# A change to a kernel

A Trainium2 kernel in raw Bass. Each change is traced through the code before it is run; then its result is given, and at the end why.

## The inputs

From the reference program:

~~~python
D_MODEL = 1024
BATCH = 1
SEQ = 512
DEPTH = 2
N_MIXERS = 2
SSM_GROUP = 16
SSM_GROUPS = D_MODEL // SSM_GROUP
SSM_STATE = 64
CONV_WIDTH = 3
FFN_HIDDEN = ((8 * D_MODEL + 3 * 256 - 1) // (3 * 256)) * 256
N_SSM_LAYERS = (DEPTH + 1) // 2
N_CONV_LAYERS = DEPTH // 2
RMS_EPS = 1e-6
DT_MIN = 1e-3
DT_MAX = 1e-1
N_ATTN_LAYERS = (DEPTH + 1) // 2
N_HGRN_LAYERS = DEPTH // 2
ATTN_HEAD_DIM = 64
ATTN_HEADS = D_MODEL // ATTN_HEAD_DIM
DILATED_PATTERNS = ((128, 1), (512, 4), (2048, 16))
N_GROUPS = len(DILATED_PATTERNS)
ROPE_THETA = 10000.0
HGRN_EXPAND = 128
HGRN_HEADS = D_MODEL // HGRN_EXPAND
HGRN_DK = HGRN_EXPAND
HGRN_DV = D_MODEL // HGRN_HEADS
HGRN_CHUNK = 64
D_FF = 4 * D_MODEL
LN_EPS = 1e-5
DEEPNORM_ALPHA = (2 * DEPTH) ** 0.25
DEEPNORM_BETA = (8 * DEPTH) ** -0.25
F32 = jnp.float32
_drawn_inputs = setup_inputs
def setup_inputs(seed=0):
    out = dict(first_inputs(seed))
    for name, value in second_inputs(seed + 1).items():
        if name != "x":
            out[name + "_2"] = value
    return out
def setup_inputs(seed=0):
    import zlib
    import numpy as np
    out = dict(_drawn_inputs(seed))
    spreads = {}
    factors = {'norm1_g': 4.498,
     'norm2_g': 6.319,
     'b_ada': 2.91,
     'ssm_a_re': 64.0,
     'ssm_a_im': 47.384,
     'ssm_log_step': 55.64,
     'ssm_b_re': 64.0,
     'ssm_b_im': 64.0,
     'ssm_c_re': 64.0,
     'ssm_c_im': 64.0,
     'final_g': 2.819,
     'hgrn_norm_g_2': 24.077,
     'lb_logits_2': 8.0}
    for name, (base, spread) in spreads.items():
        noise = np.random.default_rng([zlib.crc32(name.encode()), seed]).standard_normal(out[name].shape)
        drawn = base * np.exp(spread * noise) if base else spread * noise
        out[name] = __import__('jax').numpy.asarray(drawn.astype(out[name].dtype))
    for name, factor in factors.items():
        out[name] = (out[name] * factor).astype(out[name].dtype)
    return out
~~~

## The kernel

This version passes the check below. Parts that the changes do not touch are left out, as marked.

~~~python
import itertools
import math
from contextlib import ExitStack
import numpy as np
from concourse import mybir
from concourse.alu_op_type import AluOpType as ALU
F32 = mybir.dt.float32
F32R = mybir.dt.float32r
BF16 = mybir.dt.bfloat16
I32 = mybir.dt.int32
ACT = mybir.ActivationFunctionType
AX = mybir.AxisListType
P = 128
D = 1024
T = 512
KT = D // P
# ... lines 17 to 20 left out
CL = 8
NC_S5 = T // CL
# ... lines 23 to 25 left out
N_ADA_PE = 8
# ... lines 27 to 61 left out
    before = 0 if n == 1 else 10 + 12 * (n - 2)
# ... lines 63 to 67 left out
    before = 0 if n == 1 else 7 + 9 * (n - 2)
# ... lines 69 to 75 left out
def half_width(p):
    if P_CONV <= p < P_CONVO:
        return (4 * 384, 4 * 384)
    if P_ATTN <= p < P_ATTNO:
        return (4 * 384, 4 * 384)
    if P_HGRN <= p < P_HGRNO:
        return (2048, 2048) if p in (P_HGRN, P_HGRNO - 1) else (1024, 1024)
    if p in (P_FFN_A + 15, P_FFN_A + 16, P_FFN_B + 15, P_FFN_B + 16):
        return (2048, 1024)
    return (2048, 2048)
def build(nc, xT, xU, cT, cC, adap, adaw, bada, norms, s5a, s5bc, s5d, wstream, convw, lnp, hgn, lbl,
          rot, masks, hmask, consts, jsel, gsel, out):
    with ExitStack() as ctx:
        masks = masks.bitcast(BF16)
        def sem(name):
            return ctx.enter_context(nc.semaphore(name))
# ... lines 92 to 96 left out
        MODS = sb("MODS", [P, 96])
        NRM = sb("NRM", [P, 5, KT])
# ... lines 99 to 105 left out
        Rn = sb("Rn", [P, T])
# ... lines 107 to 112 left out
        PS = ctx.enter_context(nc.psum_tensor("PS", [P, 8, 512], F32))
# ... lines 114 to 116 left out
        etmp = sb("etmp", [P, 2, 8, 4, 16], c=s5)
# ... lines 118 to 121 left out
        AB_U = sb("AB_U", [P, 8, 16], c=s5)
        S5A = sb("S5A", [P, 3, 32], c=s5)
        BM = sb("BM", [P, 2, 64], c=s5)
        prmi = sb("prmi", [P, 32], I32, c=s5)
        XU = sb("XU", [P, 64, NC_S5], c=s5)
# ... lines 127 to 129 left out
        bada_s = sb("bada_s", [P, 48], c=s5)
# ... lines 131 to 133 left out
        PH = sb("PH", [P, 7, 32], c=s5)
# ... lines 135 to 137 left out
        ABg = sb("ABg", [P, 8, 16], c=s5)
        JS = sb("JS", [1, 8, P], c=s5)
        prm = sb("prm", [P, 24, 32], c=s5)
        AP_ = sb("AP_", [P, 2, 9, 32], c=s5)
        QP = sb("QP", [P, 2, 8, 32], c=s5)
        AB_f = sb("AB_f", [P, 2, KT], c=s5)
# ... lines 144 to 195 left out
        Hr = (Rn, HS1)
# ... lines 197 to 205 left out
        cv.close()
        consts_in = sem("consts_in")
        s5a_in, bc_in, c_in, cst_in = sem("s5a_in"), sem("bc_in"), sem("c_in"), sem("cst_in")
# ... lines 209 to 215 stand in the diff
        ada2_used, c2_in, c2_act = sem("ada2_used"), sem("c2_in"), sem("c2_act")
        split_h = sem("split_h")
        split_l = sem("split_l")
# ... lines 219 to 237 left out
        class Order:
            def __init__(self, eng, s):
                self.eng, self.s, self.n = eng, s, 0
            def step(self, ins):
                ins.then_inc(self.s, 1)
                self.n += 1
            def sync(self):
                self.eng.wait_ge(self.s, self.n)
            def link(self, ins):
                self.step(ins)
                self.sync()
        s5_s = {n: sem("s5_" + n) for n in (
            "fir", "mods", "cact", "ab", "sel", "rn", "ru", "abu", "tab", "e", "f", "tr", "ftc", "kx", "kf", "inc",
            "xin", "inter", "yi", "y", "gh", "gl", "xr", "us", "xu", "u", "f1", "row", "col", "rnp", "bb", "nc", "prm_a", "prm_v")}
# ... lines 252 to 314 left out
            "gl")}
        block = ctx.enter_context(nc.Block())
        def by_class(a):
# ... lines 318 to 323 stand in the diff
            return a.rearrange("p (r n) -> p n r", r=4)[:, 64 * h:64 * h + 64, :]
        def class_columns(a, h):
            return a.rearrange("p (r n) -> p r n", r=4)[:, :, 64 * h:64 * h + 64]
# ... lines 327 to 330 left out
        def _(sp):
            sp.dma_start(S5A[:, :, :], s5a).then_inc(s5a_in, 16)
            sp.dma_start(cs[:, :], cC).then_inc(c_in, 16)
            sp.dma_start(X[:, :, :], xT).then_inc(x_in, 16)
            sp.dma_start(cst[:, 0:3 * P], consts[:, :]).then_inc(cst_in, 16)
            for a in range(2):
                sp.dma_start(raw[:, a, :], adap[a]).then_inc(raw_in[a], 16)
            sp.dma_start(BC[:, :, :, :], s5bc).then_inc(bc_in, 16)
            for i in range(4):
                sp.dma_start(ada_land[i][:, :], adap[2 + i]).then_inc(land_in[i], 16)
            for dst, src in ((BM[:, :, :], hmask[:, 4 * P + T:].rearrange("p (x n) -> p x n", x=2)), (NRM[:, :, :], norms), (bada_s[:, :], bada[:, 0:48]),
                             (S5D[:, :], s5d), (GS[:, :], gsel), (JS[:, :, :], jsel)):
                sp.dma_start(dst, src).then_inc(consts_in, 16)
# ... lines 344 to 350 stand in the diff
                for h in range(2):
                    if isinstance(p, int) and p == 0:
                        sp.wait_ge(ada_pe, N_ADA_PE - 1 + h)
                    else:
                        sp.wait_ge(split_l, 2 * p - 1 + h)
                    sp.dma_start(raw[:, h, 0:widths[h]], wstream[p][:, h * HALF:h * HALF + widths[h]]).then_inc(raw_in[h], 16)
            def load_run(first, end):
                with sp.Fori(0, end - first) as i:
                    load(first + i, half_width(first))
            def load_swiglu(first):
                load_run(first, first + 15)
                load(first + 15, half_width(first + 15))
                load(first + 16, half_width(first + 16))
            load(0, half_width(0))
# ... lines 365 to 371 left out
            sp.wait_ge(hid_l, HID["C"])
            for dst, src in ((ROT[:, :, :], rot[:, :, :]), (MK[:, :, :], masks[:, :, :])):
                sp.dma_start(dst, src).then_inc(late_in, 16)
            load_run(P_ATTN + 2, P_ATTNO)
            load_run(P_ATTNO, P_FFN_C + 2)
            sp.wait_ge(nm_x, tiles_done(5, 7, 1))
            for dst, src in ((HM[:, :, :], hmask[:, 0:4 * P].rearrange("p (r k) -> p r k", r=4)), (RST[:, :], hmask[:, 4 * P:4 * P + T])):
                sp.dma_start(dst, src).then_inc(late_in, 16)
# ... lines 380 to 383 left out
            sp.wait_ge(nm_l, normed_done(8, 7, 0))
            sp.dma_start(out[:, :, half(0)], X[:, :, half(0)]).then_inc(out_done, 16)
            for k in range(0, KT, 2):
                sp.wait_ge(nm_l, normed_done(8, k + 1, 1))
                sp.dma_start(out[:, k:k + 2, half(1)], X[:, k:k + 2, half(1)]).then_inc(out_done, 16)
            sp.wait_ge(out_done, 16 * 5)
        @block.tensor
        def _(pe):
# ... lines 392 to 403 left out
            pe.wait_ge(cst_in, 16)
            for k in range(KT):
                pe.wait_ge(nm_sq, k + 1)
# ... lines 407 to 412 stand in the diff
                else:
                    pe.wait_ge(raw_in[k % 2], 16 if k < 2 else 32)
                    w = raw[:, k % 2, :]
                for a in range(4):
                    last = mm(PS[32 * a:32 * a + 32, 3, :], csb[:, k, :], w[:, a * T:(a + 1) * T], start=k == 0, stop=k == KT - 1, skip_group_check=True)
                last.then_inc(ada_pe, 1)
            pe.wait_ge(s5_s["row"], 1)
# ... lines 420 to 431 stand in the diff
                    pe.wait_ge(s5_s["ftc"], 2 * t + c)
                for i in range(4):
                    last = nc.tensor.transpose(PS[:, 1, i * P:(i + 1) * P], Ft[:, t % 2, c, i, :, :].rearrange("p j h -> p (j h)"), ident)
                last.then_inc(s5_s["tr"], 1)
            def s5_lags(t):
# ... lines 437 to 441 left out
                for c in range(2):
                    for e in range(2):
                        r = slice(64 * e, 64 * e + 64)
# ... lines 445 to 468 left out
            mm(PS[:, 5, P:2 * P], GS[:, 0:P], ABg[:, :, :].rearrange("p g a -> p (g a)"), start=True, stop=True).then_inc(s5_s["sel"], 1)
            pe.wait_ge(s5_s["abu"], 1)
            s5_increments(0)
            for t in range(KT):
# ... lines 473 to 479 left out
                if t:
                    pe.wait_ge(s5_s["yi"], t)
# ... lines 482 to 500 left out
                pe.wait_ge(s5_s["yi"], t + 1)
# ... lines 502 to 930 left out
        def _(act):
            o = Order(act, a_ord)
            A = nc.scalar.activation
            def squares(n, ks, h=None):
                c = slice(0, T) if h is None else half(h)
                for k in ks:
                    if n:
                        act.wait_ge(nm_x, tiles_done(n, k, h))
                    if n == 0 and k >= 2:
                        act.wait_ge(nm_mm, k - 1)
                    if n and k < 2:
                        act.wait_ge(nm_mm, 8 + 2 * (n - 1))
                    if n and k >= 3:
                        act.wait_ge(nm_sa, square_adds_done(n, k - 2, h))
                    A(SQA if n and k == 0 else sq[:, k % 2, c], X[:, k, c], ACT.Square).then_inc(nm_sq, 1)
            def rsqrt_estimate(n, h):
# ... lines 947 to 949 left out
                A(Rn[:, c], nv[:, 1, c], ACT.Exp, scale=-0.5).then_inc(nm_r0, 1)
# ... lines 951 to 968 left out
            def normed(n, h, ks, shift):
                c = half(h)
                for k in ks:
# ... lines 972 to 976 left out
                    if n < 8:
                        A(Hh[:, k, c], t, ACT.Identity, bias=shift(k)).then_inc(nm_h, 1)
                    if n in LN_INDEX:
                        A(X[:, k, c], t, ACT.Identity, bias=shift(k)).then_inc(nm_xb if n < 8 else nm_l, 1)
            def norm(n, shift=None):
# ... lines 982 to 988 left out
                squares(n, (4, 5), 1)
                normed(n, 0, (2, 3), shift)
                squares(n, (6, 7), 1)
# ... lines 992 to 998 left out
                normed(n, 1, range(KT), shift)
                if n in LN_INDEX and n < 8:
# ... lines 1001 to 1014 stand in the diff
            A(yv[:, :], PS[:, 5, :], ACT.Square).then_inc(nm_r0, 1)
            act.wait_ge(bc_in, 16)
            nc.scalar.mul(nC[:, :, :, :], BC[:, 2:4, :, :], -1.0).then_inc(s5_s["nc"], 1)
            act.wait_ge(s5_s["prm_v"], 2)
            nc.scalar.copy(RHO[:, :, 1:], prm[:, 12, :].rearrange("p (i o) -> p i o", o=1).broadcast_to([P, 32, NC_S5 - 1])).then_inc(rho_done, 1)
            act.wait_ge(s5_s["rn"], 1)
            nc.scalar.copy(PS[:, 2, :], Rn[:, :]).then_inc(s5_s["rnp"], 1)
            act.wait_ge(ada_pe, N_ADA_PE)
# ... lines 1023 to 1030 left out
                    act.wait_ge(s5_s["kx"], t - 1)
                nc.scalar.copy(Bb[:, t % 2].rearrange("p c (i h) -> p c i h", i=4), Ft[:, t % 2, :, :, 0, :]).then_inc(s5_s["bb"], 1)
            def s5_u(t):
# ... lines 1034 to 1039 stand in the diff
                last.then_inc(s5_s["u"], 1)
            s5_ft(0)
            s5_uu(0)
            s5_u(0)
            s5_uu(1)
            for t in range(KT):
# ... lines 1046 to 1050 left out
                nc.scalar.copy(Yi[:, :, :, :].rearrange("p j g h -> p g j h"),
                               PS[:, 5, :].rearrange("p (g j h) -> p g j h", g=4, j=8)).then_inc(s5_s["yi"], 1)
# ... lines 1053 to 1062 left out
            for j in range(4):
# ... lines 1064 to 1079 left out
                if j < 3:
                    act.wait_ge(hid_t, 2 * j + 2)
                    act.sem_inc(free_act, 1)
# ... lines 1083 to 1098 left out
            act.sem_inc(free_act, 1)
# ... lines 1100 to 1105 left out
            def act_free(n_hid_t):
                act.wait_ge(hid_t, n_hid_t)
                act.sem_inc(free_act, 1)
# ... lines 1109 to 1123 left out
            def down_pair(p):
                ahead(p)
                act.sem_inc(free_act, 1)
# ... lines 1127 to 1165 left out
            def attn_exp(un, r):
                for h in range(2):
                    act.wait_ge(at_s["max"], 8 * un + 2 * r + h + 1)
                    j = 2 * (r % 2) + h
                    A(Pr[h][:, :], Pr[h][:, :], ACT.Exp, bias=sm[:, 0, j:j + 1], scale=-1.0, accum_out=sm[:, 1, j:j + 1]).then_inc(at_s["p"], 1)
# ... lines 1171 to 1187 left out
            def attn_v0(un):
                for i, lo, hi in ((9, 0, 4), (10, 4, 6)):
                    act.wait_ge(at_s["v0x"], 2 * un + i - 8)
                    nc.scalar.copy(V0[:, lo:hi, :].rearrange("p j e -> p (j e)"), PS[:, attn_bank(un, i), 0:(hi - lo) * P]).then_inc(at_s["v0"], 1)
            for un in range(8):
                p = P_ATTN + 3 * un
                for i in range(9):
                    if i == 0:
                        if un:
                            attn_v12(un - 1, 8)
                            attn_v0(un - 1)
                            act.sem_inc(free_act, 3)
# ... lines 1200 to 1214 left out
            act.sem_inc(free_act, 2)
# ... lines 1216 to 1222 left out
            act.sem_inc(free_act, 1)
            act.sem_inc(free_act, 1)
# ... lines 1225 to 1306 left out
            act.sem_inc(free_act, P_HGRNO - P_HGRN)
            hg_core(3, P_HGRNO + 1, None)
            act.sem_inc(free_act, 1)
# ... lines 1310 to 1314 left out
        def _(dve):
            o = Order(dve, v_ord)
            V_ = nc.vector
            TT, TS, STT = V_.tensor_tensor, V_.tensor_scalar, V_.scalar_tensor_tensor
            link, step, sync = o.link, o.step, o.sync
            def low(p, widths):
                s = p % 2
                for h in range(2):
                    dve.wait_ge(split_h, 2 * p + h + 1)
                    w = w_high(p, h, widths[h]).bitcast(F32)
                    TT(w_low(p, h, widths[h]), raw[:, h, 0:widths[h]], w, ALU.subtract).then_inc(split_l, 1)
            def low_half(p, h):
                dve.wait_ge(split_h, 2 * p + h + 1)
                w = half_width(p)[h]
                TT(w_low(p, h, w), raw[:, h, 0:w], w_high(p, h, w).bitcast(F32), ALU.subtract).then_inc(split_l, 1)
            def ahead(p):
                if p + 1 < N_PAIRS:
                    low(p + 1, half_width(p + 1))
            def newton(r, v, a, b):
                link(TT(a, r, r, ALU.mult))
                link(STT(b, a, -0.5, v, ALU.mult, ALU.mult))
# ... lines 1336 to 1384 stand in the diff
            step(V_.memset(RHO[:, :, 0:1], 0.0))
            step(V_.memset(CS[:, 0, :, 0:1], 1.0))
            step(V_.memset(Xin[:, :, :, 0:1], 0.0))
            link(V_.memset(CS[:, 1, :, 0:1], 0.0))
# ... lines 1389 to 1392 left out
            link(TS(rot_s[:, 1], SH[:, :, :], -2.0, 1.0, ALU.mult, ALU.add))
            ar, ai = AP_[:, 0, :, :], AP_[:, 1, :, :]
            step(V_.memset(ar[:, 0, :], 1.0))
# ... lines 1396 to 1425 stand in the diff
                def both(a):
                    return a.rearrange("p (o i) c -> p o i c", o=1).broadcast_to([P, 2, w, n])
                y = rot_s[:, :, k + 1, lo:hi].rearrange("p x (i o) -> p x i o", o=1).broadcast_to([P, 2, w, n])
                p0 = PS[:, 6:8, :].rearrange("p b n -> p (b n)")[:, 0:2 * w * n].rearrange("p (x i c) -> p x i c", x=2, i=w)
                p1 = ct[:, 0:2 * w * n].rearrange("p (x i c) -> p x i c", x=2, i=w)
                step(TT(p0, both(CS[:, 0, lo:hi, 0:n]), y, ALU.mult))
                link(TT(p1, both(CS[:, 1, lo:hi, 0:n]), y, ALU.mult))
                step(TT(CS[:, 0, lo:hi, n:2 * n], p0[:, 1], p1[:, 0], ALU.subtract))
                link(TT(CS[:, 1, lo:hi, n:2 * n], p0[:, 0], p1[:, 1], ALU.add))
            dve.wait_ge(nm_mm, 8)
            TS(PS[:, 7, :], PS[:, 7, :], RMS_EPS, None, ALU.add).then_inc(nm_v, 1)
# ... lines 1437 to 1439 left out
            link(STT(yv[:, :], yv[:, :], -0.5, PS[:, 7, :], ALU.mult, ALU.mult))
            STT(Rn[:, :], yv[:, :], 1.5, PS[:, 5, :], ALU.add, ALU.mult).then_inc(s5_s["rn"], 1)
            dve.wait_ge(s5_s["rn"], 1)
            def s5_u(t):
                if t >= 2:
                    dve.wait_ge(s5_s["fir"], t - 1)
                STT(u_s[:, t % 2, :], X[:, t, :], AB_f[:, 0, t:t + 1], PS[:, 2, :], ALU.mult, ALU.mult).then_inc(s5_s["xr"], 1)
# ... lines 1447 to 1452 stand in the diff
                dve.wait_ge(s5_s["kx"], t + 1)
                if t:
                    dve.wait_ge(s5_s["fir"], t)
                link(TT(Kf[:, :, :], PS[:, 3, :].rearrange("p (l n) -> p l n", l=8), BM[:, 0:1, :].broadcast_to([P, 8, 64]), ALU.mult))
                STT(Kf[:, 0, :], BM[:, 1, :], S5D[:, t:t + 1], Kf[:, 0, :], ALU.mult, ALU.add).then_inc(s5_s["kf"], 1)
            def s5_f1(t):
# ... lines 1459 to 1466 stand in the diff
                TT(Ft[:, b, 1], p0, p1, ALU.add).then_inc(s5_s["f1"], 1)
                dve.wait_ge(s5_s["f1"], t + 1)
            fl = "p i c -> p (i c)"
            def s5_states(t):
                def twice(a):
                    return a.rearrange("p (o n) -> p o n", o=1).broadcast_to([P, 2, 4 * NC_S5])
# ... lines 1473 to 1476 left out
                step(TT(Q, S, co, ALU.mult))
                step(TT(rt[:, :, :], S, si, ALU.mult))
                sync()
                step(TT(Q[:, 0], Q[:, 0], rt[:, 1], ALU.add))
                step(TT(Q[:, 1], Q[:, 1], rt[:, 0], ALU.subtract))
                sync()
                for c in range(2):
                    step(V_.tensor_tensor_scan(S[:, c], rho, Q[:, c], 0.0, ALU.mult, ALU.add))
                sync()
                step(TT(Q, S, co, ALU.mult))
                step(TT(rt[:, :, :], S, si, ALU.mult))
# ... lines 1488 to 1491 left out
                step(TT(Xin[:, 0, :, 1:], q[0], r2[1], ALU.subtract))
                step(TT(Xin[:, 1, :, 1:], q[1], r2[0], ALU.add))
                sync()
                dve.sem_inc(s5_s["xin"], 1)
            def s5_low(t):
                dve.wait_ge(s5_s["gh"], t + 1)
                TT(Gl[:, t, :], PS[:, 7, :], Gh[:, t, :].bitcast(F32), ALU.subtract).then_inc(s5_s["gl"], 1)
# ... lines 1499 to 1532 stand in the diff
                    s5_uu(t + 2)
                if t + 2 < KT:
# ... lines 1535 to 1542 stand in the diff
                for m in range(2):
                    w = adab[:, a % 2, m * D:(m + 1) * D]
                    x = 2 * ADA2[a] + m
                    ins = STT(w, w, 1.0, c_act2[:, :], ALU.mult, ALU.mult, accum_out=MODS[:, x:x + 1])
                    if m:
                        ins.then_inc(ada2_used, 1)
                    else:
                        step(ins)
            def add_square(n, k, h=0):
                f = first_halved(n)
                c = slice(0, T) if k < f else half(h)
# ... lines 1554 to 1557 left out
            for j in range(4):
# ... lines 1559 to 1567 left out
                if j == 3:
                    link(TT(MODS[:, 24:40], MODS[:, 24:40], bada2[:, 8:24], ALU.add))
                    link(STT(AM[:, 1, :], MODS[:, 32:40], 1.0, NRM[:, 1, :], ALU.add, ALU.mult))
                    dve.sem_inc(s5_s["mods"], 1)
# ... lines 1572 to 1578 left out
                for m in range(2):
# ... lines 1580 to 1582 left out
                    STT(tmp[:, 2 + m, :], v, MODS[:, 16 + t:17 + t], tmp[:, m, :], ALU.mult, ALU.mult).then_inc(hid_f, 1)
                    dve.wait_ge(hid_f, t + 1)
                    TT(X[:, t, :], X[:, t, :], tmp[:, 2 + m, :], ALU.add).then_inc(nm_x, 1)
                dve.sem_inc(free_dve, 1)
            def gated_tile(m, h):
                p, t, c = P_SSM + 3, 6 + m, half(h)
                dve.wait_ge(hid_t, 6 + 2 * h + m + 1)
                STT(tmp[:, 2 + m, c], half_tile(p, h, 2 * m), MODS[:, 16 + t:17 + t], tmp[:, m, c], ALU.mult, ALU.mult).then_inc(hid_f, 1)
                dve.wait_ge(hid_f, 6 + 2 * h + m + 1)
                TT(X[:, t, c], X[:, t, c], tmp[:, 2 + m, c], ALU.add).then_inc(nm_x, 1)
            NORM = {
# ... lines 1594 to 1602 left out
            def rstd(n, h):
                gain, bias, eps = NORM[n]
                ln, b, c = LN_INDEX.get(n), norm_bank(n, h), half(h)
                if ln is not None:
# ... lines 1607 to 1610 left out
                    STT(nv[:, 2, c], PS[:, b, c], eps, nv[:, 0, c], ALU.add, ALU.add).then_inc(nm_v, 1)
                    for k in range(AHEAD):
                        step(TT(tmp[:, k % 4, c], X[:, k, c], mu[:, c], ALU.subtract))
                else:
                    dve.wait_ge(nm_mm, 8 + halves_done(n, h))
                    TS(nv[:, 2, c], PS[:, b, c], eps, None, ALU.add).then_inc(nm_v, 1)
                dve.wait_ge(nm_r0, 1 + halves_done(n, h))
                newton(Rn[:, c], nv[:, 2, c], nv[:, 0, c], nv[:, 1, c])
            def scaled(n, k, h):
                gain, bias, eps = NORM[n]
                c = half(h)
                t = tmp[:, k % 4, c]
                if n in LN_INDEX:
# ... lines 1624 to 1627 left out
                    STT(t, t, gain(k), Rn[:, c], ALU.mult, ALU.mult).then_inc(nm_t, 1)
                elif bias is None:
                    STT(X[:, k, c], X[:, k, c], gain(k), Rn[:, c], ALU.mult, ALU.mult).then_inc(nm_t, 1)
                else:
                    STT(t, X[:, k, c], gain(k), Rn[:, c], ALU.mult, ALU.mult).then_inc(nm_t, 1)
            def lowp(n, k, h):
                if n == 8:
                    return
                gain, bias, eps = NORM[n]
# ... lines 1637 to 1639 left out
                if bias is None:
                    TT(class_half(Hl[:, k, :], h), X[:, k, c].rearrange("p (n r) -> p n r", r=4), class_half(hh, h), ALU.subtract).then_inc(nm_l, 1)
                else:
                    STT(Hl[:, k, c], tmp[:, k % 4, c], bias(k), hh[:, c], ALU.add, ALU.subtract).then_inc(nm_l, 1)
# ... lines 1644 to 1660 left out
            dve.sem_inc(free_dve, 1)
# ... lines 1662 to 1664 left out
            def last_down(p, n, add):
# ... lines 1666 to 1702 left out
                dve.sem_inc(free_dve, 1)
# ... lines 1704 to 1712 left out
            def hidden_out(t, g):
                dve.wait_ge(hid_h, t + 1)
                TT(Gl[:, g, :], tmp[:, t % 4, :], Gh[:, g, :].bitcast(F32), ALU.subtract).then_inc(hid_l, 1)
            def up_swiglu(p, g0):
# ... lines 1717 to 1723 left out
                dve.sem_inc(free_dve, 1)
# ... lines 1725 to 1728 left out
            def down(p, m0, add, final=None, ln=False, fetch=True):
# ... lines 1730 to 1747 left out
                dve.sem_inc(free_dve, 1)
            def gated(g2):
                return lambda k, ps, c: STT(X[:, k, c], ps, MODS[:, g2 + k:g2 + k + 1], X[:, k, c], ALU.mult, ALU.add)
            def swiglu(p0, g2, n):
                p = p0
                for tiles in DFF_CHUNKS0:
# ... lines 1754 to 1762 left out
                    for d in range(2):
                        if tiles == DFF_CHUNKS0[2] and d == 1:
                            if n == 2:
# ... lines 1766 to 1769 left out
                                dve.sem_inc(s5_s["mods"], 1)
# ... lines 1771 to 1777 left out
            def gated2(g2):
                def add(k, ps, c):
                    for m in range(2):
                        STT(X[:, k + m, c], ps[:, m, :], MODS[:, g2 + k + m:g2 + k + m + 1], X[:, k + m, c], ALU.mult, ALU.add).then_inc(nm_x, 1)
# ... lines 1782 to 1790 left out
            def deepnorm2(first, n_xb=0):
                def add(k, ps, c):
# ... lines 1793 to 1795 left out
                    if first:
                        STT(x, x, ALPHA, ps, ALU.mult, ALU.add).then_inc(nm_x, 2)
# ... lines 1798 to 1800 left out
            def sq_relu(p0, n):
                for ci in range(4):
                    for j in range(2):
# ... lines 1804 to 1809 left out
                        dve.sem_inc(free_dve, 1)
# ... lines 1811 to 1821 left out
            TT(LB[:, 2, :], LB[:, 1, :], LB[:, 0, :], ALU.subtract).then_inc(lb_diff, 1)
            link(V_.memset(CVb[:, 0:2], 0.0))
            for j in range(8):
# ... lines 1825 to 1836 left out
                dve.sem_inc(free_dve, 1)
                dve.wait_ge(hid_h, t + 1)
                TT(Gl[:, j, :], tmp[:, 3, :], Gh[:, j, :].bitcast(F32), ALU.subtract).then_inc(hid_l, 1)
# ... lines 1840 to 1864 left out
            def attn_max(un, r):
                dve.wait_ge(at_s["s"], 4 * un + r + 1)
                for h in range(2):
                    j = 2 * (r % 2) + h
                    V_.tensor_tensor_reduce(Pr[h][:, :], PS[:, 4 + h, :], MK[:, r, :], -0.125, 3.0e38, ALU.add, ALU.min, sm[:, 0, j:j + 1]).then_inc(at_s["max"], 1)
            def attn_weights(un, r):
                for h in range(2):
# ... lines 1872 to 1874 left out
                    TS(Pr[h][:, :], Pr[h][:, :], sm[:, 1, j:j + 1], None, ALU.mult).then_inc(at_s["pn"], 1)
            def attn_out(un):
# ... lines 1877 to 1880 left out
                TT(Gl[:, un, :].rearrange("p (n r) -> p r n", r=4), src, hi.bitcast(F32), ALU.subtract).then_inc(at_s["otl"], 1)
            for un in range(8):
# ... lines 1883 to 1894 left out
                dve.sem_inc(free_dve, 3 if un < 7 else 2)
# ... lines 1896 to 1902 left out
            dve.sem_inc(free_dve, 1)
# ... lines 1904 to 1908 left out
            def hg_gates(un):
                for h in range(2):
# ... lines 1911 to 1913 left out
                    TS(Hf[h][:, :], Hf[h][:, :], oml, lb, ALU.mult, ALU.add).then_inc(hg_s["f"], 1)
                    dve.wait_ge(hg_s["sf"], 4 * un + 2 * h + 2)
                    TS(Hkd[h][:, :], Hemb[h][:, :], oml, None, ALU.mult).then_inc(hg_s["k1"], 1)
                if 0 < un < 3:
                    low_next(P_HGRN + 3 * un + 2)
                for h in range(2):
                    g = 2 * un + h
                    dve.wait_ge(hg_s["ln"], g + 1)
                    V_.tensor_tensor_scan(Hb[h][:, :], RST[:, :], Hf[h][:, :], 0.0, ALU.mult, ALU.add).then_inc(hg_s["b"], 1)
                    dve.wait_ge(hg_s["b"], g + 1)
                    bb = Hb[h][:, :].rearrange("p (c i) -> p c i", i=64)
                    TT(Hf[h][:, :].rearrange("p (c i) -> p c i", i=64), bb[:, :, 63:64].broadcast_to([P, 8, 64]), bb, ALU.subtract).then_inc(hg_s["bd"], 1)
# ... lines 1926 to 2002 left out
        def _(pool):
            g_ = nc.gpsimd
            n = [0]
            def link(ins):
                ins.then_inc(pord, 1)
                n[0] += 1
                pool.wait_ge(pord, n[0])
# ... lines 2010 to 2021 left out
            def s5_e(t):
                b, i0 = t % 2, 4 * t
                def coef(c):
                    return AP_[:, c, 1:, i0:i0 + 4].rearrange("p j (i o) -> p j i o", o=1).broadcast_to([P, 8, 4, 16])
# ... lines 2026 to 2053 left out
def layout(x, c, norm1_g, norm2_g, w_ada, b_ada, ssm_a_re, ssm_a_im, ssm_log_step, ssm_b_re, ssm_b_im, ssm_c_re, ssm_c_im,
# ... lines 2055 to 2144 left out
    ang = (np.arange(T, dtype=f)[:, None] * inv.astype(f)[None, :]).astype(f)
# ... lines 2146 to 2193 left out
~~~

## The check

Each version is built for the chip and then run in the instruction-level simulator with its race detector on. The run must end, and the outputs must be finite and agree with the reference within bounds. A version can fail by a data race, a semaphore race, a deadlock, NaN or inf, wrong values, a read of memory that it has not written, or a refusal by the build. The simulator fills memory that was never written with NaN and refuses most reads of bytes that still belong to an earlier tile.

## Change 1, to the kernel above

~~~diff
--- before.py
+++ after.py
@@ -209,7 +209,7 @@
         land_in = [sem("land_in" + str(i)) for i in range(4)]
         ada_pe, rho_done = sem("ada_pe"), sem("rho_done")
         x_in = sem("x_in")
-        xu_in = sem("xu_in")
+        xu_in, xu2_in = sem("xu_in"), sem("xu2_in")
         late_in = sem("late_in")
         raw_in = [sem("raw_in0"), sem("raw_in1")]
         ada2_in = [sem("ada2_in0"), sem("ada2_in1")]
@@ -318,6 +318,9 @@
             return a.rearrange("p (r n) -> p n r", r=4)
         def qcoef(t, c):
             return QP[:, c, :, 4 * t:4 * t + 4].rearrange("p j (i o) -> p i j o", o=1).broadcast_to([P, 4, 8, 16])
+        QPP = PS[:, 0, 0:384].rearrange("p (c j i) -> p c j i", c=2, j=8)
+        def qcoef_ps(t, c):
+            return QPP[:, c, :, 4 * t - 8:4 * t - 4].rearrange("p j (i o) -> p i j o", o=1).broadcast_to([P, 4, 8, 16])
         def bmat(t, c):
             return BC[:, c, 4 * t:4 * t + 4, :].rearrange("p i (o h) -> p i o h", o=1).broadcast_to([P, 4, 8, 16])
         def class_half(a, h):
@@ -344,7 +347,8 @@
             for a in range(6, N_ADA_PE):
                 sp.wait_ge(ada_pe, a - 5)
                 sp.dma_start(raw[:, a % 2, :], adap[a]).then_inc(raw_in[a % 2], 16)
-            sp.dma_start(XU[:, :, :], xU).then_inc(xu_in, 16)
+            sp.dma_start(XU[:, 0:16, :], xU[:, 0:16, :]).then_inc(xu_in, 16)
+            sp.dma_start(XU[:, 16:64, :], xU[:, 16:64, :]).then_inc(xu2_in, 16)
             for dst, src in ((LNP[:, :, :], lnp), (CW[:, :, :], convw), (HG[:, :], hgn), (LB[:, 0:2, :], lbl)):
                 sp.dma_start(dst, src).then_inc(late_in, 16)
             def load(p, widths):
@@ -407,6 +411,13 @@
                 mm(PS[:, 7, :], ones_d, sq[:, k % 2, :], start=k == 0, stop=k == KT - 1).then_inc(nm_mm, 1)
             pe.wait_ge(s5_s["cact"], 1)
             for k in range(N_ADA_PE):
+                if k == N_ADA_PE - 2:
+                    pe.wait_ge(consts_in, 16 * 6)
+                    pe.wait_ge(s5_s["rn"], 1)
+                    rr = Rn[0:1, :].rearrange("p (c j) -> p j c", j=CL)
+                    for j in range(CL):
+                        last = mm(PS[:, 5, 0:NC_S5], JS[:, j, :], rr[:, j, :], start=j == 0, stop=j == CL - 1)
+                    last.then_inc(s5_s["ru"], 1)
                 if 2 <= k < 6:
                     pe.wait_ge(land_in[k - 2], 16)
                     w = ada_land[k - 2][:, :]
@@ -420,12 +431,6 @@
             for j in range(4):
                 last = mm(PS[:, 4, 4 * j:4 * j + 4], arow[:, j * P:(j + 1) * P], ident.rearrange("p (a x) -> p a x", a=4)[:, :, 0], start=True, stop=True)
             last.then_inc(s5_s["col"], 1)
-            pe.wait_ge(consts_in, 16 * 6)
-            pe.wait_ge(s5_s["rn"], 1)
-            rr = Rn[0:1, :].rearrange("p (c j) -> p j c", j=CL)
-            for j in range(CL):
-                last = mm(PS[:, 5, 0:NC_S5], JS[:, j, :], rr[:, j, :], start=j == 0, stop=j == CL - 1)
-            last.then_inc(s5_s["ru"], 1)
             def s5_transposes(t, c):
                 pe.wait_ge(s5_s[("f", "f1")[c]], t + 1)
                 if t or c:
@@ -1001,14 +1006,14 @@
                     act.wait_ge(nm_xb, 16 * (LN_INDEX[n] + 1))
             act.wait_ge(c_in, 16)
             A(csb[:, :, :], cs[:, :].rearrange("p (k o) -> p k o", o=1).broadcast_to([P, KT, 32]), ACT.Silu).then_inc(s5_s["cact"], 1)
+            nc.scalar.preload_act_table(ACT.Sin)
             act.wait_ge(x_in, 16)
-            squares(0, range(4))
-            nc.scalar.preload_act_table(ACT.Sin)
+            squares(0, range(2))
             act.wait_ge(s5_s["prm_v"], 1)
             A(PS[:, 0, 0:224], PH[:, :, :].rearrange("p k i -> p (k i)"), ACT.Sin).then_inc(s5_s["prm_a"], 1)
             A(SH[:, :, :], PH[:, :, :], ACT.Sin, scale=0.5).then_inc(s5_s["prm_a"], 1)
-            squares(0, range(4, KT))
             nc.scalar.preload_act_table_set("natural_log_exp_and_others")
+            squares(0, range(2, KT))
             act.wait_ge(nm_v, 1)
             o.link(A(yv[:, :], PS[:, 7, :], ACT.Ln))
             o.link(A(PS[:, 5, :], yv[:, :], ACT.Exp, scale=-0.5))
@@ -1034,6 +1039,8 @@
                 act.wait_ge(s5_s["xr"], t + 1)
                 A(u_s[:, t % 2, :], u_s[:, t % 2, :], ACT.Identity, bias=AB_f[:, 1, t:t + 1]).then_inc(s5_s["us"], 1)
             def s5_uu(t):
+                if t == 0:
+                    act.wait_ge(s5_s["abu"], 1)
                 act.wait_ge(s5_s["xu"], t + 1)
                 for g in range(8):
                     last = A(U_s[:, t % 2, g, :], U_s[:, t % 2, g, :], ACT.Identity, scale=AB_U[:, g, t:t + 1], bias=AB_U[:, g, 8 + t:9 + t])
@@ -1336,49 +1343,64 @@
                 link(STT(r, b, 1.5, r, ALU.add, ALU.mult))
             dve.wait_ge(s5a_in, 16)
             pr = [prm[:, i, :] for i in range(24)]
-            def exp_acc(dst, x):
-                n, r, q, m = pr[12], pr[13], pr[14], pr[15]
-                link(TS(m, x, -87.3, None, ALU.is_ge))
-                link(TS(r, x, -87.0, 88.0, ALU.max, ALU.min))
-                link(TS(q, r, 1.0 / math.log(2.0), 12582912.0, ALU.mult, ALU.add))
-                link(TS(n, q, -12582912.0, None, ALU.add))
-                link(STT(r, n, -0.693359375, r, ALU.mult, ALU.add))
-                link(STT(r, n, 2.12194440e-4, r, ALU.mult, ALU.add))
-                link(TS(q, r, 1.0 / 5040, 1.0 / 720, ALU.mult, ALU.add))
-                for cf in (1.0 / 120, 1.0 / 24, 1.0 / 6, 0.5, 1.0, 1.0):
-                    link(TT(q, q, r, ALU.mult))
-                    link(TS(q, q, cf, None, ALU.add))
-                link(TS(prmi[:, :], n, 127.0, 8388608.0, ALU.add, ALU.mult))
-                link(TT(q, q, prmi[:, :].bitcast(F32), ALU.mult))
-                link(TT(dst, q, m, ALU.mult))
+            MAGIC = 12582912.0
+            n, r, q, m, s = pr[12], pr[13], pr[14], pr[15], pr[7]
             lr, dt, li = pr[0], pr[1], S5A[:, 1, :]
-            link(TS(lr, S5A[:, 0, :], -1e-4, None, ALU.min))
-            exp_acc(dt, S5A[:, 2, :])
-            link(TT(pr[2], lr, dt, ALU.mult))
-            exp_acc(pr[3], pr[2])
-            link(TT(pr[4], li, dt, ALU.mult))
-            link(TS(pr[5], pr[4], 1.0 / (2 * math.pi), 12582912.0, ALU.mult, ALU.add))
-            link(TS(pr[5], pr[5], -12582912.0, None, ALU.add))
+            step(TS(lr, S5A[:, 0, :], -1e-4, None, ALU.min))
+            step(TS(m, S5A[:, 2, :], -87.3, None, ALU.is_ge))
+            link(TS(r, S5A[:, 2, :], -87.0, 88.0, ALU.max, ALU.min))
+            step(TT(pr[17], lr, lr, ALU.mult))
+            link(TS(q, r, 1.0 / math.log(2.0), MAGIC, ALU.mult, ALU.add))
+            step(TT(pr[16], li, li, ALU.mult))
+            link(TS(n, q, -MAGIC, None, ALU.add))
+            step(TT(pr[17], pr[17], pr[16], ALU.add))
+            link(STT(r, n, -0.693359375, r, ALU.mult, ALU.add))
+            step(V_.reciprocal(pr[17], pr[17]))
+            link(STT(r, n, 2.12194440e-4, r, ALU.mult, ALU.add))
+            step(TS(prmi[:, :], n, 127.0, 8388608.0, ALU.add, ALU.mult))
+            link(TS(q, r, 1.0 / 5040, 1.0 / 720, ALU.mult, ALU.add))
+            step(TT(s, m, prmi[:, :].bitcast(F32), ALU.mult))
+            link(TT(q, q, r, ALU.mult))
+            for cf in (1.0 / 120, 1.0 / 24, 1.0 / 6, 0.5, 1.0):
+                link(STT(q, q, cf, r, ALU.add, ALU.mult))
+            link(STT(dt, q, 1.0, s, ALU.add, ALU.mult))
             c1, c2 = 6.28125, 2 * math.pi - 6.28125
             c2h = float(np.float32(np.round(c2 * 2 ** 20) / 2 ** 20))
-            def reduce_angle(dst, n, x):
-                link(STT(dst, n, -c1, x, ALU.mult, ALU.add))
-                link(STT(dst, n, -c2h, dst, ALU.mult, ALU.add))
-                link(STT(dst, n, -(c2 - c2h), dst, ALU.mult, ALU.add))
-            reduce_angle(pr[6], pr[5], pr[4])
-            step(TS(PH[:, 0, :], pr[6], 3.1415925, -3.1415925, ALU.min, ALU.max))
+            x, ang, trn = pr[2], pr[6], pr[5]
+            turns, angles = prm[:, 18:24, :], PH[:, 1:7, :]
+            step(TT(x, lr, dt, ALU.mult))
+            link(TT(pr[4], li, dt, ALU.mult))
+            step(TS(m, x, -87.3, None, ALU.is_ge))
+            step(TS(r, x, -87.0, 88.0, ALU.max, ALU.min))
+            link(TS(trn, pr[4], 1.0 / (2 * math.pi), MAGIC, ALU.mult, ALU.add))
+            step(TS(q, r, 1.0 / math.log(2.0), MAGIC, ALU.mult, ALU.add))
+            link(TS(trn, trn, -MAGIC, None, ALU.add))
+            step(TS(n, q, -MAGIC, None, ALU.add))
+            link(STT(ang, trn, -c1, pr[4], ALU.mult, ALU.add))
+            step(STT(r, n, -0.693359375, r, ALU.mult, ALU.add))
+            link(STT(ang, trn, -c2h, ang, ALU.mult, ALU.add))
+            step(STT(r, n, 2.12194440e-4, r, ALU.mult, ALU.add))
+            link(STT(ang, trn, -(c2 - c2h), ang, ALU.mult, ALU.add))
+            step(TS(prmi[:, :], n, 127.0, 8388608.0, ALU.add, ALU.mult))
+            step(TS(q, r, 1.0 / 5040, 1.0 / 720, ALU.mult, ALU.add))
             for k in range(1, 7):
-                step(TS(PH[:, k, :], pr[6], float(2 ** (k + 2)), None, ALU.mult))
+                step(TS(PH[:, k, :], ang, float(2 ** (k + 2)), None, ALU.mult))
+            step(TS(PH[:, 0, :], ang, 3.1415925, -3.1415925, ALU.min, ALU.max))
             sync()
-            turns, angles = prm[:, 12:18, :], PH[:, 1:7, :]
-            link(TS(turns, angles, 1.0 / (2 * math.pi), 12582912.0, ALU.mult, ALU.add))
-            link(TS(turns, turns, -12582912.0, None, ALU.add))
-            reduce_angle(angles, turns, angles)
+            step(TT(s, m, prmi[:, :].bitcast(F32), ALU.mult))
+            step(TT(q, q, r, ALU.mult))
+            link(TS(turns, angles, 1.0 / (2 * math.pi), MAGIC, ALU.mult, ALU.add))
+            step(STT(q, q, 1.0 / 120, r, ALU.add, ALU.mult))
+            link(TS(turns, turns, -MAGIC, None, ALU.add))
+            step(STT(q, q, 1.0 / 24, r, ALU.add, ALU.mult))
+            link(STT(angles, turns, -c1, angles, ALU.mult, ALU.add))
+            step(STT(q, q, 1.0 / 6, r, ALU.add, ALU.mult))
+            link(STT(angles, turns, -c2h, angles, ALU.mult, ALU.add))
+            step(STT(q, q, 0.5, r, ALU.add, ALU.mult))
+            link(STT(angles, turns, -(c2 - c2h), angles, ALU.mult, ALU.add))
             TS(angles, angles, 3.1415925, -3.1415925, ALU.min, ALU.max).then_inc(s5_s["prm_v"], 1)
-            step(TT(pr[17], lr, lr, ALU.mult))
-            link(TT(pr[18], li, li, ALU.mult))
-            link(TT(pr[17], pr[17], pr[18], ALU.add))
-            link(V_.reciprocal(pr[17], pr[17]))
+            link(STT(q, q, 1.0, r, ALU.add, ALU.mult))
+            link(STT(pr[3], q, 1.0, s, ALU.add, ALU.mult))
             link(TT(pr[12], pr[3], pr[3], ALU.mult))
             link(TT(pr[12], pr[12], pr[12], ALU.mult))
             TT(pr[12], pr[12], pr[12], ALU.mult).then_inc(s5_s["prm_v"], 1)
@@ -1396,30 +1418,38 @@
             step(V_.memset(ai[:, 0, :], 0.0))
             step(TT(ar[:, 1, :], pr[3], cos, ALU.mult))
             link(TT(ai[:, 1, :], pr[3], sin, ALU.mult))
-            def cmul(dr, di, xr, xi, yr, yi, t0, t1):
-                step(TT(t0, xr, yr, ALU.mult))
-                link(TT(t1, xi, yi, ALU.mult))
-                link(TT(t0, t0, t1, ALU.subtract))
-                step(TT(t1, xr, yi, ALU.mult))
-                link(TT(di, xi, yr, ALU.mult))
-                step(TT(di, di, t1, ALU.add))
-                link(V_.tensor_copy(dr, t0))
-            link(TS(pr[16], ar[:, 1, :], -1.0, None, ALU.add))
-            step(TT(pr[18], pr[16], lr, ALU.mult))
-            link(TT(pr[19], ai[:, 1, :], li, ALU.mult))
-            link(TT(pr[18], pr[18], pr[19], ALU.add))
-            link(TT(QP[:, 0, 0, :], pr[18], pr[17], ALU.mult))
-            step(TT(pr[18], ai[:, 1, :], lr, ALU.mult))
-            link(TT(pr[19], pr[16], li, ALU.mult))
-            link(TT(pr[18], pr[18], pr[19], ALU.subtract))
-            link(TT(QP[:, 1, 0, :], pr[18], pr[17], ALU.mult))
+            part = etmp[:, :, :, :, :].rearrange("p c l i h -> p (c l i h)").rearrange("p (x j i) -> p x j i", x=4, i=32)
+            def products4(xr, xi, yr, yi, n):
+                step(TT(part[:, 0, 0:n], xr, yr, ALU.mult))
+                step(TT(part[:, 1, 0:n], xi, yi, ALU.mult))
+                step(TT(part[:, 2, 0:n], xr, yi, ALU.mult))
+                link(TT(part[:, 3, 0:n], xi, yr, ALU.mult))
+            def sums2(dr, di, n):
+                step(TT(dr, part[:, 0, 0:n], part[:, 1, 0:n], ALU.subtract))
+                link(TT(di, part[:, 2, 0:n], part[:, 3, 0:n], ALU.add))
             def rep(x, n):
                 return x.rearrange("p (o i) -> p o i", o=1).broadcast_to([P, n, 32])
-            for lo, n in ((1, 1), (1, 2), (1, 4)):
-                cmul(ar[:, n + 1:2 * n + 1, :], ai[:, n + 1:2 * n + 1, :], ar[:, 1:n + 1, :], ai[:, 1:n + 1, :],
-                     rep(ar[:, n, :], n), rep(ai[:, n, :], n), prm[:, 16:16 + n, :], prm[:, 20:20 + n, :])
-            cmul(QP[:, 0, 1:8, :], QP[:, 1, 1:8, :], ar[:, 1:8, :], ai[:, 1:8, :], rep(QP[:, 0, 0, :], 7), rep(QP[:, 1, 0, :], 7),
-                 etmp[:, 0, 0:7, 0:2, :].rearrange("p m a h -> p m (a h)"), etmp[:, 1, 0:7, 0:2, :].rearrange("p m a h -> p m (a h)"))
+            def square(n):
+                products4(ar[:, 1:n + 1, :], ai[:, 1:n + 1, :], rep(ar[:, n, :], n), rep(ai[:, n, :], n), n)
+            def squared(n):
+                sums2(ar[:, n + 1:2 * n + 1, :], ai[:, n + 1:2 * n + 1, :], n)
+            step(TS(pr[16], ar[:, 1, :], -1.0, None, ALU.add))
+            square(1)
+            step(TT(pr[18], pr[16], lr, ALU.mult))
+            step(TT(pr[19], ai[:, 1, :], li, ALU.mult))
+            step(TT(pr[20], ai[:, 1, :], lr, ALU.mult))
+            step(TT(pr[21], pr[16], li, ALU.mult))
+            squared(1)
+            step(TT(pr[18], pr[18], pr[19], ALU.add))
+            step(TT(pr[20], pr[20], pr[21], ALU.subtract))
+            square(2)
+            step(TT(QP[:, 0, 0, :], pr[18], pr[17], ALU.mult))
+            step(TT(QP[:, 1, 0, :], pr[20], pr[17], ALU.mult))
+            squared(2)
+            square(4)
+            squared(4)
+            products4(ar[:, 1:8, :], ai[:, 1:8, :], rep(QP[:, 0, 0, :], 7), rep(QP[:, 1, 0, :], 7), 7)
+            sums2(QP[:, 0, 1:8, :], QP[:, 1, 1:8, :], 7)
             dve.sem_inc(s5_s["tab"], 1)
             def double(k, lo, hi):
                 n, w = 1 << k, hi - lo
@@ -1447,6 +1477,8 @@
             def s5_uu(t):
                 if t >= 2:
                     dve.wait_ge(s5_s["inc"], t - 1)
+                if t == 2:
+                    dve.wait_ge(xu2_in, 16)
                 TT(U_s[:, t % 2], XU[:, 8 * t:8 * t + 8, :], PS[:, 0, 448:].rearrange("p (o c) -> p o c", o=1).broadcast_to([P, 8, NC_S5]),
                    ALU.mult).then_inc(s5_s["xu"], 1)
             def s5_kf(t):
@@ -1459,8 +1491,9 @@
                 b = t % 2
                 p0 = PS[:, 6, :].rearrange("p (i j h) -> p i j h", i=4, j=8)
                 p1 = rt[:, :, :].rearrange("p x n -> p (x n)").rearrange("p (i j h) -> p i j h", i=4, j=8)
-                step(TT(p0, qcoef(t, 0), bmat(t, 1), ALU.mult))
-                link(TT(p1, qcoef(t, 1), bmat(t, 0), ALU.mult))
+                coef = qcoef_ps if t >= 2 else qcoef
+                step(TT(p0, coef(t, 0), bmat(t, 1), ALU.mult))
+                link(TT(p1, coef(t, 1), bmat(t, 0), ALU.mult))
                 if t >= 2:
                     dve.wait_ge(s5_s["tr"], 2 * t - 2)
                     dve.wait_ge(s5_s["bb"], t - 1)
@@ -1499,34 +1532,40 @@
             dve.wait_ge(bc_in, 16)
             s5_f1(0)
             double(4, 0, 32)
+            dve.wait_ge(s5_s["ru"], 1)
+            step(V_.tensor_copy(PS[:, 0, 448:], PS[:, 5, 0:NC_S5]))
             double(5, 0, 16)
             dve.wait_ge(consts_in, 16 * 6)
             dve.wait_ge(s5_s["col"], 1)
-            link(TT(MODS[:, 0:16].rearrange("p (a j) -> p j a", a=4), PS[:, 4, 0:16].rearrange("p (j a) -> p j a", j=4),
-                    bada_s[:, 0:16].rearrange("p (a j) -> p j a", a=4), ALU.add))
-            step(V_.tensor_copy(AB_f[:, 1, :], MODS[:, 0:8]))
-            link(STT(AB_f[:, 0, :], MODS[:, 8:16], 1.0, NRM[:, 0, :], ALU.add, ALU.mult))
-            TT(ABg[:, :, :], AB_f[:, :, :].rearrange("p (o a) t -> p o (a t)", o=1).broadcast_to([P, 8, 16]),
+            sums, bias = PS[:, 4, 0:16].rearrange("p (j a) -> p j a", j=4), bada_s[:, 0:16].rearrange("p (a j) -> p j a", a=4)
+            step(TT(PS[:, 4, 40:48].rearrange("p (a j) -> p j a", a=2), sums[:, :, 0:2], bias[:, :, 0:2], ALU.add))
+            link(TT(PS[:, 4, 24:32].rearrange("p (a j) -> p j a", a=2), sums[:, :, 2:4], bias[:, :, 2:4], ALU.add))
+            link(STT(PS[:, 4, 32:40], PS[:, 4, 24:32], 1.0, NRM[:, 0, :], ALU.add, ALU.mult))
+            step(V_.tensor_copy(AB_f[:, :, :].rearrange("p a t -> p (a t)"), PS[:, 4, 32:48]))
+            TT(ABg[:, :, :], PS[:, 4, 32:48].rearrange("p (o x) -> p o x", o=1).broadcast_to([P, 8, 16]),
                GS[:, P:].rearrange("p (g o) -> p g o", o=1).broadcast_to([P, 8, 16]), ALU.mult).then_inc(s5_s["ab"], 1)
+            dve.wait_ge(xu_in, 16)
+            s5_uu(0)
+            dve.wait_ge(s5_s["sel"], 1)
+            V_.tensor_copy(AB_U[:, :, :].rearrange("p g a -> p (g a)"), PS[:, 5, P:2 * P]).then_inc(s5_s["abu"], 1)
+            sync()
             dve.wait_ge(s5_s["rnp"], 1)
             dve.wait_ge(x_in, 16)
             s5_u(0)
-            dve.wait_ge(s5_s["ru"], 1)
-            dve.wait_ge(s5_s["sel"], 1)
-            step(V_.tensor_copy(AB_U[:, :, :].rearrange("p g a -> p (g a)"), PS[:, 5, P:2 * P]))
-            link(V_.tensor_copy(PS[:, 0, 448:], PS[:, 5, 0:NC_S5]))
-            dve.sem_inc(s5_s["abu"], 1)
-            dve.wait_ge(xu_in, 16)
-            s5_uu(0)
             double(5, 16, 32)
+            link(V_.tensor_copy(QPP[:, :, :, :], QP[:, :, :, 8:32]))
             s5_uu(1)
             dve.wait_ge(rho_done, 1)
             s5_states(0)
             s5_f1(1)
             for t in range(KT):
-                s5_kf(t)
+                if t < KT - 1:
+                    s5_kf(t)
                 if t:
                     s5_low(t - 1)
+                if t == KT - 1:
+                    s5_kf(t)
+                    low(0, half_width(0))
                 if t + 1 < KT:
                     s5_u(t + 1)
                 if t + 2 < KT:
@@ -1535,8 +1574,6 @@
                     s5_f1(t + 2)
                 if t + 1 < KT:
                     s5_states(t + 1)
-                if t == KT - 2:
-                    low(0, half_width(0))
             s5_low(KT - 1)
             def ada2(a):
                 dve.wait_ge(ada2_in[a % 2], 16 * (a // 2 + 1))
~~~

### Trace

1. Hunks in order.
- `xu2_in` is a new semaphore. `QPP` views `PS[:,0,0:384]` as 2x8x24, and `qcoef_ps` indexes it.
- SP splits the XU load at group 16.
- PE moves the eight `ru` matmuls (bank 5, 0:64) ahead of ada trip k=6.
- ACT moves its table preloads and splits its squares 2 + 6. `s5_uu(0)` gains a wait on `abu`.
- DVE interleaves the two exponentials with the angle reduction, using `pr[7]`, `pr[12..17]`, `prm[18:24]` and `prmi`.
- DVE builds powers and QP through `part`, a view of `etmp`.
- `s5_uu(2)` waits on `xu2_in`, and `s5_f1(t>=2)` reads PSUM coefficients.
- The AB tail goes through bank 4 columns 24:48, and MODS 0:16 is no longer written.
- On the last trip `s5_kf(7)` follows `s5_low(6)`, and `low(0)` follows both.

2. XU. Trips 0 and 1 read XU groups 0:8 and 8:16, both inside 0:16 and behind `wait_ge(xu_in, 16)`. Trip 2 reads 16:24 after `wait_ge(xu2_in, 16)`, and trip 7 reads 56:64 on the same queue later. Each semaphore carries one DMA, so 16 means all data landed.

3. PE `ru`. Can k=6 block for ever? It needs `consts_in` 96, and those six DMAs are issued before SP's first `ada_pe` wait. It also needs `rn`, which needs `nm_mm` 8, and PE issued those matmuls earlier. ACT reaches its `nm_v` wait after `prm_v` 1 and all squares, and waits for `ada_pe` 8 only after `rnp`. No cycle appears. Trips 6 and 7 of ada still accumulate in bank 3. The `start` of `ru` clears bits only in bank 5, as the Trainium skill's PSUM page states for `first_mm`, so the ada sum keeps its bits.

4. Bank 5. ACT's `Exp` and `Square` on bank 5 precede the DVE STT that raises `rn`. DVE copies 0:64 to `PS[:,0,448:]` after `ru`. The next printed PE write there is `sel` at 128:256, whose operand ABg is written after that copy. PE's wait for `ab` stands in left-out lines. The copy is a `step`, and the links of `double(5,0,16)` sync it before `s5_uu(0)` reads it.

5. ACT. Square counts stay 2 + 6 = 8 and k>=2 still waits `nm_mm` k-1. The page on activation tables puts cheap functions in every set, and it lists square among the 1-ULP functions. A load is placed where needed, so running Square under another preload changes cost only.

6. First exponential. m and lr are stepped and r's link syncs them. `pr[17]` = lr^2 is synced by q's link and `pr[16]` by n's link. The sum is then taken, synced by r's link, and inverted. `prmi` is synced by q's link before s reads it. Horner: (q*r + 1/120)*r ... + 1.0)*r, then +1 times s, gives the old polynomial with the mask and power of two folded into s.

7. Second exponential. x and m are synced by `pr[4]`'s and trn's links. r is synced by the first trn link before q, and q by the second before n. n is synced by the first ang link before r, and each later r update has an ang link between. The PH steps read the linked ang, then `sync()`. q's steps for 1/120, 1/24, 1/6 and 0.5 each have a turns or angles link between. The link of (q+1)*r and then `pr[3]` follow. `turns` at 18:24 spares `pr[17]`. PH[:,0] is synced before the TS that raises `prm_v`. The old `pr[16]` and `prmi` readers are finished before their overwrites.

8. Power table. `part` is 1024/(4*32) = 8 rows for n of at most 7. `square(1)` ends linked, which covers `pr[16]`. `squared(1)` writes index 2 and syncs `pr[18..21]`. `square(2)` reads 1:3, and its link syncs the new `pr[18]` and `pr[20]`. `squared(2)` writes 3:5 and syncs QP 0. `square(4)` reads 1:5 and `squared(4)` writes 5:9, filling the 9 entries. The product signs are those of `cmul`. QP 0 is (a-1) times conj(lambda) over |lambda|^2, as before. The last op is a link, so `tab` rises after all `part` reads, before any pool user of `etmp` that waits for it.

9. AB tail. Sums are [P,4,4] over j,a. a=0:2 goes to 40:48 (shift) and a=2:4 to 24:32 (scale), and the output view is j,a with a=2. The STT makes the gain at 32:40. 32:48 is then gain followed by shift, which matches AB_f's (a t). Each of these instructions has one PSUM input. AB_f is a step, closed by `sync()` after the `abu` copy and before `s5_u(0)` takes it as a scalar. ACT sees it through `xr`. Bank 4 on PE: `col` finished before DVE begins, and the printed later step (`sel`) is in bank 5. No printed line reads MODS 0:16 any more.

10. AB_U. `s5_uu(0)` on DVE now precedes the AB_U copy, so `xu` no longer implies AB_U. ACT's added `act.wait_ge(s5_s["abu"], 1)` supplies that order, and later trips follow in queue order. DVE's wait for `sel` comes after `ab` was raised, and ACT's `s5_uu(0)` raises nothing that PE is shown to need before `sel`.

11. QPP. It covers ACT's Sin output at 0:224. Could those sines still be needed? The doublings read `rot_s` and SH is separate. The last of them, `double(5, 16, 32)`, ends linked before the copy into QPP, so the overwrite comes after these reads on the same engine. QPP 0:384 misses 448:512. Index for t=2 is 0:4 against QP 8:12; for t=7 it is 20:24 against 28:32. The copy is linked before `s5_f1(2)`. The TT takes one PSUM input and one from BC, and its output in bank 6 is legal. No printed line gives bank 0 to another engine during the loop, where DVE already reads rU from it.

12. Last trip. Does `s5_low(6)` before `s5_kf(7)` lock? It waits `gh` 7, which needs y(6), which needs `yi` 7 and kf(6), already issued. PE's `wait_ge(yi, t + 1)` stands inside trip t, so y(6) appears not to need kf(7). Whether ACT issues gh(6) before yi(7) is in left-out lines. A deadlock would need it to come after. `low(0)` only moves later, past writes it used to precede, and stays ahead of `s5_low(7)` as before.

13. Weighing. No printed line shows a fault. The remaining hazards are gh's place on ACT and hidden users of bank 0. The riskiest new access is ACT's AB_U read, closed by the `abu` wait in `s5_uu`. The forecast is a pass.

Verdict before the run: it passes the check (chance of passing: 82 in 100).

### Result

The version passed the check. It also gave the right result on a Trainium2 chip.

## Why change 1 passed

A near version failed with a semaphore race:

~~~text
SemaphoreRace: DVE (I-19000) waits for semaphore $112 xu_in >= 16, which can be met by SP (I-73) (incremented it to 16) and also by SP (I-74) (incremented it to 32): on hardware the wait may pass after either.
~~~

From that version to this one:

~~~diff
--- before.py
+++ after.py
@@ -210,5 +210,5 @@
         ada_pe, rho_done = sem("ada_pe"), sem("rho_done")
         x_in = sem("x_in")
-        xu_in = sem("xu_in")
+        xu_in, xu2_in = sem("xu_in"), sem("xu2_in")
         late_in = sem("late_in")
         raw_in = [sem("raw_in0"), sem("raw_in1")]
@@ -348,6 +348,6 @@
                 sp.wait_ge(ada_pe, a - 5)
                 sp.dma_start(raw[:, a % 2, :], adap[a]).then_inc(raw_in[a % 2], 16)
-            for g in (slice(0, 16), slice(16, 64)):
-                sp.dma_start(XU[:, g, :], xU[:, g, :]).then_inc(xu_in, 16)
+            sp.dma_start(XU[:, 0:16, :], xU[:, 0:16, :]).then_inc(xu_in, 16)
+            sp.dma_start(XU[:, 16:64, :], xU[:, 16:64, :]).then_inc(xu2_in, 16)
             for dst, src in ((LNP[:, :, :], lnp), (CW[:, :, :], convw), (HG[:, :], hgn), (LB[:, 0:2, :], lbl)):
                 sp.dma_start(dst, src).then_inc(late_in, 16)
@@ -1479,5 +1479,5 @@
                     dve.wait_ge(s5_s["inc"], t - 1)
                 if t == 2:
-                    dve.wait_ge(xu_in, 32)
+                    dve.wait_ge(xu2_in, 16)
                 TT(U_s[:, t % 2], XU[:, 8 * t:8 * t + 8, :], PS[:, 0, 448:].rearrange("p (o c) -> p o c", o=1).broadcast_to([P, 8, NC_S5]),
                    ALU.mult).then_inc(s5_s["xu"], 1)
~~~

The easiest place to break was the split of the XU load. SP starts two DMAs, groups 0:16 and 16:64, with no wait between them. DVE needs only the first for `s5_uu(0)` and `s5_uu(1)`, and the second from `s5_uu(2)` on.

The near version let both raise `xu_in`. DVE's `wait_ge(xu_in, 16)` could then be met by either DMA, which is what the message says of I-73 and I-74. Likely it is the wait before `s5_uu(0)`, since that is the one at 16. The rule comes from the message. The Trainium skill's DMA page supports it: completion is not FIFO per issuing engine, and with two DMAs in flight on one semaphore the later one's engine completions can fill the count while the first has not fully landed. The product could then read stale XU.

Here the second DMA raises `xu2_in`, and trip 2 has `dve.wait_ge(xu2_in, 16)`. Each 16 has one source. Before the change one DMA loaded all of XU, so `xu_in` had one source too.

The other moved read also holds. DVE's `s5_uu(0)` now precedes the copy into AB_U, so `xu` no longer covers it; `act.wait_ge(s5_s["abu"], 1)` orders ACT's scale and bias read. No run of a version without that wait is shown.

The trace in hindsight. The forecast was right. Step 2 decided the near version's point: "Each semaphore carries one DMA, so 16 means all data landed." It did not spell out that a shared semaphore would race. Step 10 closed the AB_U read by its own line.

The recounts hold: 8 rows of `part`, 24 QPP columns, powers filling indices 1 to 8, trip 7 at 20:24.

Step 12 rested on left-out lines for where ACT raises `gh`, step 11 for other users of bank 0, and step 9 for readers of MODS 0:16. The pass shows no deadlock, race or wrong value from these in the simulator, and the chip run gave the right result.

To carry over. When one DMA load is split so that a reader can start on the first part, check that each part has its own semaphore, or that a wait separates the two DMAs; issue order on one queue does not say which DMA met the count.
